# A change to a kernel

A Trainium2 kernel in Tile for eight cores. Each change is traced through the code before it is run; then its result is given, and at the end why.

## The inputs

From the reference program:

~~~python
D_MODEL = 1024
BATCH = 1
SEQ = 512
DEPTH = 2
CHUNK = 64
N_MIXERS = 2
EPS = 1e-6
A_HEADS = 16
A_HEAD_DIM = 64
A_KV_HEADS = 2
A_GROUP = A_HEADS // A_KV_HEADS
A_WINDOW = 128
A_WINDOW_CHUNKS = A_WINDOW // CHUNK
ROPE_THETA = 500000.0
ROPE_DIM = A_HEAD_DIM // 4
A_Q_COLS = A_HEADS * A_HEAD_DIM
A_KV_COLS = A_KV_HEADS * A_HEAD_DIM
A_IN_COLS = A_Q_COLS + 2 * A_KV_COLS
R_HEADS = 4
R_QK_DIM = D_MODEL // R_HEADS
R_V_DIM = 2 * D_MODEL // R_HEADS
R_ROT_BASE = 10000.0
R_QK_COLS = R_HEADS * R_QK_DIM
R_V_COLS = R_HEADS * R_V_DIM
R_IN_COLS = 2 * R_QK_COLS + 2 * R_V_COLS
D_FF = 2816
CONV_WIDTH = 3
N_A_LAYERS = (DEPTH + 1) // 2
N_B_LAYERS = DEPTH // 2
kernel_name = "hybrid_swa_sink_retention_convffn"
_drawn_inputs = setup_float32
def setup_float32(seed: int = 0) -> dict:
    key = jax.random.key(0)
    ks = jax.random.split(key, 14)
    f32 = jnp.float32
    def w(k, shape, fan_in):
        return jax.random.normal(k, shape, f32) * (fan_in ** -0.5)
    return {
        "x": jax.random.normal(ks[0], (BATCH, SEQ, D_MODEL), f32),
        "norm1_g": 1.0 + 0.02 * jax.random.normal(ks[1], (DEPTH, D_MODEL), f32),
        "norm2_g": 1.0 + 0.02 * jax.random.normal(ks[2], (DEPTH, D_MODEL), f32),
        "attn_w_qkv": w(ks[3], (N_A_LAYERS, D_MODEL, A_IN_COLS), D_MODEL),
        "attn_w_o": w(ks[4], (N_A_LAYERS, A_Q_COLS, D_MODEL), A_Q_COLS),
        "attn_q_gain": 1.0 + 0.02 * jax.random.normal(ks[5], (N_A_LAYERS, A_HEAD_DIM), f32),
        "attn_k_gain": 1.0 + 0.02 * jax.random.normal(ks[6], (N_A_LAYERS, A_HEAD_DIM), f32),
        "attn_sinks": 0.5 * jax.random.normal(ks[7], (N_A_LAYERS, A_HEADS), f32),
        "ret_w_in": w(ks[8], (N_B_LAYERS, D_MODEL, R_IN_COLS), D_MODEL),
        "ret_w_o": w(ks[9], (N_B_LAYERS, R_V_COLS, D_MODEL), R_V_COLS),
        "ffn_w_up": w(ks[10], (DEPTH, D_MODEL, 2 * D_FF), D_MODEL),
        "ffn_conv_w": w(ks[11], (DEPTH, CONV_WIDTH, 1, 2 * D_FF), CONV_WIDTH),
        "ffn_conv_b": 0.01 * jax.random.normal(ks[12], (DEPTH, 2 * D_FF), f32),
        "ffn_w_down": w(ks[13], (DEPTH, D_FF, D_MODEL), D_FF),
    }
def setup_float32(seed=0):
    import zlib
    import numpy as np
    out = dict(_drawn_inputs(seed))
    spreads = {}
    factors = {'attn_q_gain': 8.0,
     'attn_k_gain': 8.0,
     'attn_sinks': 8.0,
     'ffn_conv_b': 4.667,
     'norm2_g': 2.923}
    for name, (base, spread) in spreads.items():
        noise = np.random.default_rng([zlib.crc32(name.encode()), seed]).standard_normal(out[name].shape)
        drawn = base * np.exp(spread * noise) if base else spread * noise
        out[name] = __import__('jax').numpy.asarray(drawn.astype(out[name].dtype))
    for name, factor in factors.items():
        out[name] = (out[name] * factor).astype(out[name].dtype)
    return out
def setup_inputs():
    return {k: jnp.asarray(v).astype(jnp.bfloat16) for k, v in setup_float32(0).items()}
~~~

## The kernel

This version passes the check below.

~~~python
import math
import numpy as np
import concourse.bass as bass
from concourse import mybir
BF = mybir.dt.bfloat16
F32 = mybir.dt.float32
F16 = mybir.dt.float16
ALU = mybir.AluOpType
AF = mybir.ActivationFunctionType
AX = mybir.AxisListType
P = 128
T = 512
D = 1024
NH = 2
TH = T // NH
KT = D // P
EPS = 1e-6
C = 8
FF = 2816
FS = FF // C
MP = [128, 128, 96]
SL = [8, 8, 6]
ALL = ("core_a", "core_b", "hbm")
def input_shard_spec():
    return {
        "attn_w_o": (None, None, ALL),
        "ret_w_o": (None, None, ALL),
        "ffn_w_down": (None, None, ALL),
    }
def _host_tables():
    import ml_dtypes
    f = np.float32
    bf = ml_dtypes.bfloat16
    pos = np.arange(T, dtype=f)
    inv = np.power(f(500000.0), -np.arange(8, dtype=f) * f(2.0) / f(16.0)).astype(f)
    ang = pos[:, None] * inv[None, :]
    ca, sa = np.cos(ang).astype(f), np.sin(ang).astype(f)
    arot = np.concatenate([ca, ca, -sa, sa], axis=1)
    arot = arot.reshape(4, P, 32).transpose(1, 0, 2).reshape(P, 128)
    inv = np.power(f(10000.0), -np.arange(128, dtype=f) * f(2.0) / f(256.0)).astype(f)
    ang = inv[:, None] * pos[None, :]
    rc, rs = np.cos(ang), np.sin(ang)
    ident = np.eye(P, dtype=f)
    pairs = np.zeros((P, 4), f)
    for r in range(C):
        pairs[r, r // 2] = 1
    cb = np.concatenate([ident, np.ones((P, P), f), pairs], axis=1).astype(bf)
    rr = np.concatenate([rc, rs], axis=1).astype(bf)
    lg = np.log1p(-np.power(f(2.0), f(-5.0) - np.arange(4, dtype=f))).astype(f)
    s = np.arange(P)[:, None]
    t = np.arange(T)[None, :]
    ok = (s // 64) <= (t // 64)
    dec = np.where(ok[None], np.exp(lg[:, None, None] * np.abs(t - s)[None].astype(f)), 0.0) / 16.0
    return arot.astype(f), cb, rr, dec.astype(f)
def kernel(tc, ins, outs):
    nc = tc.nc
    out = outs[0]
    x = ins["x"]
    arot_np, cb_np, rr_np, dec_np = _host_tables()
    arot_d = nc.inline_tensor(arot_np, name="arot_tab")
    cb_d = nc.inline_tensor(cb_np, name="cb_tab")
    rr_d = nc.inline_tensor(rr_np, name="rr_tab")
    dec_d = nc.inline_tensor(dec_np, name="dec_tab")
    sp, ac = nc.sync, nc.scalar
    V, A, PE = nc.vector, nc.scalar, nc.tensor
    pid_s = sp.partition_id()
    pid_a = ac.partition_id()
    from contextlib import ExitStack
    es = ExitStack()
    with es:
        es.enter_context(tc.manual_schedule(engines={mybir.EngineType.PE}))
        cp = es.enter_context(tc.sbuf_pool(name="cp", bufs=1))
        wk = es.enter_context(tc.sbuf_pool(name="wk", bufs=2))
        early_cm = tc.sbuf_pool(name="early", bufs=1)
        ea = early_cm.__enter__()
        pm = es.enter_context(tc.psum_pool(name="pm", bufs=4))
        pt = es.enter_context(tc.psum_pool(name="pt", bufs=2))
        pst = es.enter_context(tc.psum_pool(name="pst", bufs=1))
        pw = es.enter_context(tc.psum_pool(name="pw", bufs=1))
        def ct(name, shape, dt=BF, tag=None):
            return cp.tile(shape, dt, name=name, tag=tag or name)
        def et(name, shape, dt=BF, bufs=2):
            return ea.tile(shape, dt, name=name, tag=name, bufs=bufs)
        def mm(o, l, r, st, sp_):
            PE.matmul(o, l, r, start=st, stop=sp_)
        wz = ct("wz", [P, 512])
        V.memset(wz[:], 0.0)
        def warm(n, w=512):
            ps = pw.tile([P, 512], F32, name="warm")
            for _ in range(n):
                mm(ps[:, 0:w], wz[:, 0:P], wz[:, 0:w], True, True)
        xt = [et(f"xt{i}", [P, D], bufs=1) for i in range(4)]
        wq = et("wq", [P, KT, 256], bufs=1)
        wo = ct("wo", [P, KT, P])
        cb = ct("cb", [P, 260])
        arot = ct("arot", [P, 4, 32], F32)
        rr = ct("rr", [P, 2, T])
        dec = ct("dec", [P, T], F32)
        xown = ct("xown", [P, 4, P])
        wup = [[ct(f"wup0{ab}", [P, KT, FS]) for ab in range(2)], None]
        wdn = [ct("wdn0", [P, 22, P]), None]
        wri = [ct(f"wri{n}", [P, KT, 256]) for n in range(4)]
        wro = ct("wro", [P, 16, P])
        grow = ct("grow", [11, P])
        crow = ct("crow", [16, FS])
        Gt = ct("Gt", [P, 2, 64])
        sk = ct("sk", [P, 2])
        ident = cb[:, 0:128]
        ones = cb[:, 128:256]
        pairs = cb[0:8, 256:260]
        sp.dma_start(out=cb[:], in_=cb_d[:, :])
        for i in range(2):
            sp.dma_start(out=xt[i][:], in_=x[0, i * P:(i + 1) * P, :])
        wqd = ins["attn_w_qkv"]
        kv_a = pid_a // 4
        ac.dma_start(out=wq[:, :, 0:128], in_=wqd[0, :, bass.ds(pid_a * 128, 128)].rearrange("(k p) c -> p k c", p=P))
        ac.dma_start(out=wq[:, :, 128:192], in_=wqd[0, :, bass.ds(kv_a * 64 + 1024, 64)].rearrange("(k p) c -> p k c", p=P))
        ac.dma_start(out=wq[:, :, 192:256], in_=wqd[0, :, bass.ds(kv_a * 64 + 1152, 64)].rearrange("(k p) c -> p k c", p=P))
        sp.dma_start(out=grow[0:8, :], in_=ins["norm1_g"][0, :].rearrange("(k c) -> k c", c=P))
        for i in range(2, 4):
            sp.dma_start(out=xt[i][:], in_=x[0, i * P:(i + 1) * P, :])
        sp.dma_start(out=Gt[:, 0, :], in_=ins["attn_q_gain"][0:1, :].broadcast_to([P, 64]))
        sp.dma_start(out=Gt[:, 1, :], in_=ins["attn_k_gain"][0:1, :].broadcast_to([P, 64]))
        sp.dma_start(out=arot[:], in_=arot_d[:, :].rearrange("p (t c) -> p t c", c=32))
        sp.dma_start(out=sk[:], in_=ins["attn_sinks"][0:1, bass.ds(pid_s * 2, 2)].broadcast_to([P, 2]))
        sp.dma_start(out=wo[:], in_=ins["attn_w_o"][0].rearrange("(p k) c -> p k c", p=P))
        sp.dma_start(out=xown[:], in_=x[0, :, bass.ds(pid_s * 128, 128)].rearrange("(t p) c -> p t c", p=P))
        sp.dma_start(out=grow[8:9, :], in_=ins["norm2_g"][0:1, bass.ds(pid_s * 128, 128)])
        sp.dma_start(out=grow[9:10, :], in_=ins["norm1_g"][1:2, bass.ds(pid_s * 128, 128)])
        sp.dma_start(out=grow[10:11, :], in_=ins["norm2_g"][1:2, bass.ds(pid_s * 128, 128)])
        def load_up(l):
            for ab in range(2):
                sp.dma_start(out=wup[l][ab][:],
                             in_=ins["ffn_w_up"][l, :, bass.ds(pid_s * FS + ab * FF, FS)].rearrange("(k p) c -> p k c", p=P))
        def load_down(l):
            src = ins["ffn_w_down"][l].rearrange("(r q) c -> r q c", r=C)
            for j in range(3):
                sp.dma_start(out=wdn[l][:, 8 * j:8 * j + SL[j], :],
                             in_=src[:, j * P:j * P + MP[j], :].rearrange("r (p a) c -> r p a c", p=16))
        load_up(0)
        for l in range(2):
            for ab in range(2):
                r0 = l * 8 + ab * 4
                sp.dma_start(out=crow[r0:r0 + 3, :], in_=ins["ffn_conv_w"][l, :, 0, bass.ds(pid_s * FS + ab * FF, FS)])
                sp.dma_start(out=crow[r0 + 3:r0 + 4, :], in_=ins["ffn_conv_b"][l:l + 1, bass.ds(pid_s * FS + ab * FF, FS)])
        load_down(0)
        wrd = ins["ret_w_in"]
        hd_s = pid_s // 2
        def gate(dst, src):
            V.tensor_copy(dst, src)
        def load_ri(n, src):
            gate(wri[n][0:1, 0, 0:1], src)
            off = [hd_s * 256, hd_s * 256 + 1024, pid_s * 256 + 2048, pid_s * 256 + 4096][n]
            sp.dma_start(out=wri[n][:], in_=wrd[0, :, bass.ds(off, 256)].rearrange("(k p) c -> p k c", p=P))
        def load_ro(src):
            gate(rr[0:1, 0, 0:1], src)
            gate(dec[0:1, 0:1], src)
            gate(wro[0:1, 0, 0:1], src)
            sp.dma_start(out=rr[:], in_=rr_d[:, :].rearrange("p (a t) -> p a t", a=2))
            sp.dma_start(out=dec[:], in_=dec_d[bass.ds(hd_s, 1), :, :].rearrange("o p t -> (o p) t"))
            sp.dma_start(out=wro[:], in_=ins["ret_w_o"][0].rearrange("(k p) c -> p k c", p=P))
        warm(11)
        tg = pt.tile([P, 16], BF, name="tr")
        PE.transpose(tg[:, 0:8], grow[0:8, :], ident[0:8, 0:8])
        gc1 = ct("gc1", [P, 8], F32)
        V.tensor_copy(gc1[:], tg[:, 0:8])
        nsk = ct("nsk", [P, 2], F32)
        skf = ct("skf", [P, 2], F32)
        epsc = ct("epsc", [P, 1], F32)
        V.memset(epsc[:], EPS)
        wqs = et("wqs", [P, KT, 256], F16, bufs=1)
        id16 = ct("id16", [P, P], F16)
        go = ct("go", [P, NH, KT, TH])
        gx = [ct("gx0", [P, NH, C, TH]), ct("gx1", [P, NH, C, TH]), None]
        gst = [ct(f"gst{i}", [C, NH, TH]) for i in range(4)]
        gh = [ct("gh0", [P, NH, 22, TH], tag="gh"), None]
        late = {}
        groups = [list(range(8))]
        cc = None
        sems = []
        def open_cc(shared, n):
            nonlocal cc
            cm = tc.collective(replica_groups=groups, shared_outs=shared, sems=n)
            cc = cm.__enter__()
            sems[:] = list(cc.sems)
            return cm
        cm1 = open_cc([go[:], gx[0][:], gx[1][:], gst[0][:], gst[1][:], gh[0][:]], 16)
        def send(dst, src, pat, **kw):
            s = sems.pop(0)
            inc = cc.remote_dma_broadcast_einops(dst, src, remote_sem=s, repeat=pat, **kw)
            return s, inc, dst
        def recv(tok):
            s, inc, dst = tok
            cc.wait_inc(s, inc, acquire=[dst])
        xT = et("xT", [P, KT, T], bufs=1)
        qkT = et("qkT", [P, 2, T], F16, bufs=1)
        Vo = et("Vo", [P, 4, 64], bufs=1)
        Ve = et("Ve", [P, 5, 64], bufs=1)
        V.memset(Ve[:, 0, :], 0.0)
        x1 = ct("x1", [P, T], F32, tag="x1")
        x2 = ct("x2", [P, T], F32)
        x3b = ct("x3b", [P, T])
        u = [ct("u0", [P, 6, T + 2], tag="u"), None]
        V.memset(u[0][:, :, 0:2], 0.0)
        kr = ct("kr", [P, 2, T])
        vr = ct("vr", [P, 4, 256])
        g32 = ct("g32", [P, 3], F32)
        cw = ct("cw", [P, 3, 16], F32)
        I32 = mybir.dt.int32
        def rsqrt(o, a, n, eps):
            xe = wk.tile([P, n], F32, name=f"rq_x{n}")
            y = wk.tile([P, n], F32, name=f"rq_y{n}")
            z = wk.tile([P, n], F32, name=f"rq_z{n}")
            V.tensor_scalar(xe[:], a, eps, None, ALU.add)
            V.tensor_scalar(y[:].bitcast(I32), xe[:].bitcast(I32), 1, None, ALU.logical_shift_right)
            V.tensor_scalar(y[:].bitcast(I32), y[:].bitcast(I32), -1.0, 1594946424.6, ALU.mult, ALU.add)
            V.tensor_tensor(z[:], y[:], y[:], ALU.mult)
            V.tensor_tensor(z[:], z[:], xe[:], ALU.mult)
            V.scalar_tensor_tensor(z[:], z[:], -2.25337891, z[:], ALU.add, ALU.mult)
            V.scalar_tensor_tensor(o, z[:], 2.28256865, y[:], ALU.add, ALU.mult)
        ss = et("ss", [P, 4], F32, 1)
        rsv = et("rsv", [P, 4], F32, 1)
        sb = et("sb", [P, 4], F32, 1)
        qbs = [et("qb", [P, 2, 4, 64], F16) for _ in range(2)]
        pqs = [None] * 4
        def at_x(tt):
            junk = et("junk", [P, D], BF, 1)
            A.activation(junk[:], xt[tt][:], AF.Square, accum_out=ss[:, tt:tt + 1])
            tr = pt.tile([P, KT, P], BF, name="tr")
            for k in range(KT):
                PE.transpose(tr[:, k, :], xt[tt][:, k * P:(k + 1) * P], ident)
            V.tensor_copy(xT[:, 0:4, tt * P:(tt + 1) * P], tr[:, 0:4, :])
            A.copy(xT[:, 4:8, tt * P:(tt + 1) * P], tr[:, 4:8, :])
        def at_st(tt):
            A.activation(rsv[:, tt:tt + 1], ss[:, tt:tt + 1], AF.Ln, scale=1.0 / D, bias=epsc[:])
            A.activation(rsv[:, tt:tt + 1], rsv[:, tt:tt + 1], AF.Exp, scale=-0.5)
            V.tensor_scalar(sb[:, tt:tt + 1], ss[:, tt:tt + 1], 64 * EPS / D, 64 * EPS * EPS, ALU.mult, ALU.add)
        def at_qkv(tt):
            if tt % 2 == 0:
                pqs[tt // 2] = pm.tile([P, 2, 256], F32, name="mm")
            pq = pqs[tt // 2][:, tt % 2, :]
            for k in range(KT):
                mm(pq, xT[:, k, tt * P:(tt + 1) * P], wqs[:, k, :], k == 0, k == KT - 1)
        def at_norm(tt):
            h, i = tt // 2, tt % 2
            pq, qb = pqs[h][:, i, :], qbs[h]
            sq = et("sq", [P, 3, 64], F32)
            A.activation(sq[:].rearrange("p a d -> p (a d)"), pq[:, 0:192], AF.Square)
            s3 = et("s3", [P, 3], F32)
            V.tensor_reduce(s3[:], sq[:], AX.X, ALU.add)
            r3 = et("r3", [P, 3], F32)
            A.activation(r3[:], s3[:], AF.Ln, bias=sb[:, tt:tt + 1])
            A.activation(r3[:], r3[:], AF.Exp, scale=-0.5)
            A.mul(Vo[:, tt, :], pq[:, 192:256], rsv[:, tt:tt + 1])
            A.mul(Ve[0:64, tt, :], pq[0:64, 192:256], rsv[0:64, tt:tt + 1])
            A.mul(Ve[64:128, tt + 1, :], pq[64:128, 192:256], rsv[64:128, tt:tt + 1])
            for a in range(4):
                b = min(a, 2)
                V.scalar_tensor_tensor(qb[:, i, a, :], pq[:, b * 64:b * 64 + 64], r3[:, b:b + 1], Gt[:, b // 2, :], ALU.mult, ALU.mult)
            t1 = et("t1", [P, 4, 16], F32)
            t2 = et("t2", [P, 4, 16], F32)
            ar = lambda c, n: arot[:, tt, c:c + n].unsqueeze(1).broadcast_to([P, 4, n])
            V.tensor_tensor(t1[:], qb[:, i, :, 0:16], ar(0, 16), ALU.mult)
            V.tensor_tensor(t2[:, :, 0:8], qb[:, i, :, 8:16], ar(16, 8), ALU.mult)
            V.tensor_tensor(t2[:, :, 8:16], qb[:, i, :, 0:8], ar(24, 8), ALU.mult)
            V.tensor_tensor(qb[:, i, :, 0:16], t1[:], t2[:], ALU.add)
        ps_ = [None, None]
        def at_score(h):
            qb = qbs[h]
            tr = pt.tile([P, 2, 2, P], F16, name="tr")
            for i in range(2):
                for a in range(2):
                    PE.transpose(tr[:, a, i, :], qb[:, i, 2 * a:2 * a + 2, :].rearrange("p a d -> p (a d)"), id16[:])
            A.copy(qkT[:, :, h * TH:(h + 1) * TH], tr[:].rearrange("p a i t -> p a (i t)"))
            mx = et("mx", [P, 2, 2], F32)
            nm = et("nm", [P, 2, 2], F32)
            sm = et("sm", [P, 2, 2], F32)
            ex = et("ex", [P, 2, 2], F32)
            p_ = et("p", [P, 2, 2, P], BF)
            scs = []
            for hd in range(2):
                s_ = pm.tile([P, 2, P], F32, name="mm")
                scs.append(s_)
                q0, k0 = qkT[hd * 64:hd * 64 + 64, 0, :], qkT[hd * 64:hd * 64 + 64, 1, :]
                for i in range(2):
                    t0 = (2 * h + i) * P
                    mm(s_[64:128, i, :], q0[:, t0 + 64:t0 + 128], k0[:, t0:t0 + 128], True, True)
                    mm(s_[0:64, i, 0:64], q0[:, t0:t0 + 64], k0[:, t0:t0 + 64], True, True)
                    if t0 == 0:
                        V.memset(s_[0:64, i, 64:128], -1e30)
                    else:
                        mm(s_[0:64, i, 64:128], q0[:, t0:t0 + 64], k0[:, t0 - 64:t0], True, True)
            for hd in range(2):
                s_ = scs[hd]
                V.tensor_reduce(mx[:, hd, :], s_[:], AX.X, ALU.max)
                V.tensor_scalar(nm[:, hd, :], mx[:, hd, :], -8.0, nsk[:, hd:hd + 1], ALU.mult, ALU.min)
                for i in range(2):
                    A.activation(p_[:, hd, i, :], s_[:, i, :], AF.Exp, bias=nm[:, hd, i:i + 1], scale=8.0,
                                 accum_out=sm[:, hd, i:i + 1])
                A.activation(ex[:, hd, :], nm[:, hd, :], AF.Exp, bias=skf[:, hd:hd + 1])
                V.tensor_tensor(sm[:, hd, :], sm[:, hd, :], ex[:, hd, :], ALU.add)
                V.reciprocal(sm[:, hd, :], sm[:, hd, :])
                for i in range(2):
                    V.tensor_scalar(p_[:, hd, i, :], p_[:, hd, i, :], sm[:, hd, i:i + 1], None, ALU.mult)
            ps_[h] = p_
        def at_out(h):
            p_ = ps_[h]
            tr = pt.tile([P, 2, 2, P], BF, name="tr")
            for hd in range(2):
                for i in range(2):
                    PE.transpose(tr[:, hd, i, :], p_[:, hd, i, :], ident)
            pT = et("pT", [P, 2, 2, P], BF)
            V.tensor_copy(pT[:], tr[:])
            po = pm.tile([P, 2, P], F32, name="mm")
            for hd in range(2):
                o = po[hd * 64:hd * 64 + 64, :, :]
                for i in range(2):
                    tt = 2 * h + i
                    mm(o[:, i, 64:128], Vo[:, tt, :], pT[:, hd, i, 64:128], True, True)
                    mm(o[:, i, 0:64], Ve[:, tt, :], pT[:, hd, i, 0:64], True, True)
            oT = wk.tile([P, TH], BF, name="oT")
            A.copy(oT[:], po[:].rearrange("p i t -> p (i t)"))
            return send(go[:, h, :, :], oT[:], "R (p a) f -> S (R p) a f", sizes={"p": 16}), oT
        def x_update(h, ps, xprev, xpg, xn, gi, sti, gnext=None):
            sl = slice(h * TH, (h + 1) * TH)
            pay = wk.tile([P, TH], BF, name="pay")
            if xprev is None:
                A.activation(pay[:], ps[:], AF.Copy, scale=g32[:, gi:gi + 1])
            else:
                V.scalar_tensor_tensor(pay[:], ps[:], g32[:, gi:gi + 1], xpg[:], ALU.mult, ALU.add)
            t_x = send(gx[gi][:, h, :, :], pay[:], "R p f -> S p R f")
            if xprev is None:
                V.tensor_copy(xn[:, sl], ps[:])
            else:
                V.tensor_tensor(xn[:, sl], ps[:], xprev[:, sl], ALU.add)
            sq = wk.tile([P, TH], BF, name="sqx")
            A.activation(sq[:], ps[:] if xprev is None else xn[:, sl], AF.Square)
            st = pst.tile([P, TH], F32, name="st")
            mm(st[0:1, :], ones[:, 0:1], sq[:], True, True)
            pay2 = wk.tile([1, TH], BF, name="pay2")
            A.copy(pay2[:], st[0:1, :])
            t_s = send(gst[sti][:, h, :], pay2[:], "R p f -> S (R p) f")
            xg = None
            if gnext is not None:
                xg = wk.tile([P, TH], F32, name="xg")
                A.mul(xg[:], xn[:, sl], g32[:, gnext:gnext + 1])
            return t_x, t_s, xg, pay
        def rstd_of(h, sti, eps, name, sq=False):
            st = pst.tile([P, 2], F32, name="st")
            for i in range(2):
                mm(st[:, i:i + 1], gst[sti][:, h, i * P:(i + 1) * P], ones[0:8, 0:1], True, True)
            n = 2 if sq else 1
            rb = wk.tile([P, n, 2], BF, name=f"rb{n}")
            if sq:
                rt = wk.tile([P, 2], F32, name="rt")
                rsqrt(rt[:], st[:], 2, eps)
                V.tensor_copy(rb[:, 0, :], rt[:])
                V.tensor_tensor(rb[:, 1, :], rt[:], rt[:], ALU.mult)
            else:
                rsqrt(rb[:, 0, :], st[:], 2, eps)
            bc = pst.tile([P, n, TH], F32, name="st")
            for a in range(n):
                for i in range(2):
                    mm(bc[:, a, i * P:(i + 1) * P], rb[:, a, i:i + 1].broadcast_to([P, P]), ident, True, True)
            r = wk.tile([P, n, TH], F32, name=name)
            A.copy(r[:], bc[:])
            return r
        def attn_out(h, tok):
            recv(tok)
            ps = pm.tile([P, TH], F32, name="mm")
            for i in range(2):
                tt = 2 * h + i
                mm(ps[:, i * P:(i + 1) * P], xown[:, tt, :], ident, i == 0, False)
            for k in range(KT):
                mm(ps[:], wo[:, k, :], go[:, h, k, :], False, k == KT - 1)
            return x_update(h, ps, None, None, x1, 0, 0, 1)
        def ffn_up(l, h, toks, gi, sti):
            recv(toks[0])
            recv(toks[1])
            r = None
            res = []
            for j in range(3):
                mp = MP[j]
                hb = None
                bank = pm.tile([P, 2, TH], F32, name="mm")
                for ab in range(2):
                    ps = bank[:, ab, :]
                    for k in range(KT):
                        lh = wup[l][ab][:, k, j * P:j * P + mp]
                        mm(ps[0:mp, :], lh, gx[gi][:, h, k, :], k == 0, k == KT - 1)
                    if j == 0 and ab == 1:
                        r = rstd_of(h, sti, D * EPS, "rstd")[:, 0, :]
                        evac(l, h, 0, 0, ps0, r)
                    ps0 = ps
                    if r is None:
                        continue
                    hb = evac(l, h, j, ab, ps, r)
                res.append(send(gh[l][:, h, 8 * j:8 * j + SL[j], :], hb[0:mp, :], "R (p a) f -> S (R p) a f", sizes={"p": 16}))
            return res
        gas = {}
        def evac(l, h, j, ab, ps, r):
            mp = MP[j]
            uu = u[l][0:mp, j * 2 + ab, :]
            o = 2 + h * TH
            V.tensor_tensor(uu[:, o:o + TH], ps[0:mp, :], r[0:mp], ALU.mult)
            c = lambda tap: cw[0:mp, j, l * 8 + ab * 4 + tap:l * 8 + ab * 4 + tap + 1]
            t = wk.tile([P, TH], F32, name=f"cv{ab}")
            if ab == 0:
                A.mul(t[0:mp, :], uu[:, o:o + TH], c(2))
            else:
                A.activation(t[0:mp, :], uu[:, o:o + TH], AF.Identity, bias=c(3), scale=c(2))
            V.scalar_tensor_tensor(t[0:mp, :], uu[:, o - 1:o - 1 + TH], c(1), t[0:mp, :], ALU.mult, ALU.add)
            t2 = t
            if ab == 1:
                t2 = wk.tile([P, TH], BF, name="cbb")
            V.scalar_tensor_tensor(t2[0:mp, :], uu[:, o - 2:o - 2 + TH], c(0), t[0:mp, :], ALU.mult, ALU.add)
            if ab == 0:
                ga = wk.tile([P, TH], BF, name="ga")
                A.activation(ga[0:mp, :], t2[0:mp, :], AF.Gelu, bias=c(3))
                gas[j] = ga
                return None
            hb = wk.tile([P, TH], BF, name=f"hb{j}")
            V.tensor_tensor(hb[0:mp, :], gas[j][0:mp, :], t2[0:mp, :], ALU.mult)
            return hb
        def ffn_down(l, h, toks, xpg):
            ps = pm.tile([P, TH], F32, name="mm")
            for j in range(3):
                recv(toks[j])
                for k in range(8 * j, 8 * j + SL[j]):
                    mm(ps[:], wdn[l][:, k, :], gh[l][:, h, k, :], k == 0, k == 21)
            return x_update(h, ps, x1, xpg, x2, 1, 1, 2)
        def ret_a(h, toks):
            g_in = gx[1]
            sl = slice(h * TH, (h + 1) * TH)
            r = None
            qr = lt("qr", [P, 2, TH], BF)
            for n in (1, 0):
                raw = lt("rawqk", [P, 2, TH], BF)
                bank = pm.tile([P, 2, TH], F32, name="mm")
                for m in range(2):
                    for k in range(KT):
                        mm(bank[:, m, :], wri[n][:, k, m * P:(m + 1) * P], g_in[:, h, k, :], k == 0, k == KT - 1)
                if r is None:
                    r = rstd_of(h, 1, D * EPS, "rstd2", True)
                for m in range(2):
                    V.tensor_tensor(raw[:, m, :], bank[:, m, :], r[:, n, :], ALU.mult)
                co, si = rr[:, 0, sl], rr[:, 1, sl]
                dst = [qr[:, 0, :], qr[:, 1, :]] if n == 0 else [kr[:, 0, sl], kr[:, 1, sl]]
                ta = lt("rta", [P, 2, TH], BF)
                tb = lt("rtb", [P, 2, TH], BF)
                V.tensor_tensor(ta[:], raw[:], co.unsqueeze(1).broadcast_to([P, 2, TH]), ALU.mult)
                V.tensor_tensor(tb[:], raw[:], si.unsqueeze(1).broadcast_to([P, 2, TH]), ALU.mult)
                V.tensor_tensor(dst[0], ta[:, 0, :], tb[:, 1, :], ALU.subtract)
                V.tensor_tensor(dst[1], ta[:, 1, :], tb[:, 0, :], ALU.add)
            bank = pm.tile([P, 2, TH], F32, name="mm")
            for i in range(2):
                tt = 2 * h + i
                ps = bank[:, i, :]
                for k in range(KT):
                    mm(ps, g_in[:, h, k, i * P:(i + 1) * P], wri[2][:, k, :], k == 0, k == KT - 1)
                A.copy(vr[:, tt, :], ps)
            gs = lt("gs", [P, 2, TH], F32)
            th = lt("th", [P, 2, TH], F32)
            bank = pm.tile([P, 2, TH], F32, name="mm")
            for m in range(2):
                ps = bank[:, m, :]
                for k in range(KT):
                    mm(ps, wri[3][:, k, m * P:(m + 1) * P], g_in[:, h, k, :], k == 0, k == KT - 1)
                V.tensor_tensor(gs[:, m, :], ps, r[:, 0, :], ALU.mult)
            A.activation(th[:], gs[:], AF.Tanh, scale=0.5)
            sds = []
            nj = 2 * (h + 1)
            for j in range(nj):
                lo = max(0, j * P - h * TH)
                n = TH - lo
                if j % 2 == 0:
                    bank = pm.tile([P, 2, TH], F32, name="mm")
                ps = bank[:, j % 2, :]
                for m in range(2):
                    mm(ps[:, 0:n], kr[:, m, j * P:(j + 1) * P], qr[:, m, lo:TH], m == 0, m == 1)
                d0 = h * TH + lo - j * P
                sd = lt(f"sd{j}", [P, TH], BF)
                V.tensor_tensor(sd[:, 0:n], ps[:, 0:n], dec[:, d0:d0 + n], ALU.mult)
                sds.append((sd, lo, n))
            V.scalar_tensor_tensor(gs[:], th[:], 1.0, gs[:], ALU.add, ALU.mult)
            pay = lt("payr", [P, 2, TH], BF)
            sq = lt("sqo", [P, 2, TH], BF)
            bank = pm.tile([P, 2, TH], F32, name="mm")
            for m in range(2):
                ps = bank[:, m, :]
                for j in range(nj):
                    sd, lo, n = sds[j]
                    mm(ps[:, lo:TH], vr[:, j, m * P:(m + 1) * P], sd[:, 0:n], j == 0, j == nj - 1)
                A.activation(sq[:, m, :], ps, AF.Square)
                V.scalar_tensor_tensor(pay[:, m, :], gs[:, m, :], 0.5 * math.sqrt(512.0), ps, ALU.mult, ALU.mult)
            tok_g = send(late["gr"][:, h, :, :, :], pay[:], "R p m f -> S p R m f")
            st = pst.tile([P, TH], F32, name="st")
            for m in range(2):
                mm(st[0:1, :], ones[:, 0:1], sq[:, m, :], m == 0, m == 1)
            pay2 = wk.tile([1, TH], BF, name="pay2")
            A.copy(pay2[:], st[0:1, :])
            tok_s = send(gst[2][:, h, :], pay2[:], "R p f -> S (R p) f")
            return tok_g, tok_s
        def ret_out(h, toks, xpg):
            recv(toks[1])
            st = pst.tile([P, 2, 4], F32, name="st")
            for i in range(2):
                mm(st[:, i, :], gst[2][:, h, i * P:(i + 1) * P], pairs, True, True)
            rt = wk.tile([P, 2, 4], F32, name="rt8")
            rsqrt(rt[:].rearrange("p i a -> p (i a)"), st[:].rearrange("p i a -> p (i a)"), 8, 512 * EPS)
            recv(toks[0])
            accs = []
            for i in range(2):
                acc = None
                bank = pm.tile([P, 4, P], F32, name="mm")
                for hp in range(2):
                    ps = bank[:, 2 * hp:2 * hp + 2, :]
                    for e in range(2):
                        for k in range(4):
                            kk = (hp * 2 + e) * 4 + k
                            mm(ps[:, e, :], late["gr"][:, h, kk // 2, kk % 2, i * P:(i + 1) * P], wro[:, kk, :], k == 0, k == 3)
                    for e in range(2):
                        a = hp * 2 + e
                        nx = wk.tile([P, P], BF if a == 3 else F32, name="racb" if a == 3 else "rac")
                        if acc is None:
                            V.tensor_scalar(nx[:], ps[:, e, :], rt[:, i, a:a + 1], None, ALU.mult)
                        else:
                            V.scalar_tensor_tensor(nx[:], ps[:, e, :], rt[:, i, a:a + 1], acc[:], ALU.mult, ALU.add)
                        acc = nx
                accs.append(acc)
            ps = pm.tile([P, TH], F32, name="mm")
            for i in range(2):
                mm(ps[:, i * P:(i + 1) * P], accs[i][:], ident, True, True)
            res = x_update(h, ps, x2, xpg, late["x3"], 2, 3)
            sl = slice(h * TH, (h + 1) * TH)
            A.copy(x3b[:, sl], late["x3"][:, sl])
            return res
        def final(h, toks):
            pss = [pm.tile([P, P], F32, name="mm") for _ in range(2)]
            for i in range(2):
                tt = 2 * h + i
                mm(pss[i][:], x3b[:, tt * P:(tt + 1) * P], ident, True, False)
            for j in range(2):
                recv(toks[j])
                for i in range(2):
                    for k in range(8 * j, 8 * j + 8):
                        mm(pss[i][:], gh[1][:, h, k, i * P:(i + 1) * P], wdn[1][:, k, :], False, False)
            recv(toks[2])
            for i in range(2):
                tt = 2 * h + i
                for k in range(16, 22):
                    mm(pss[i][:], gh[1][:, h, k, i * P:(i + 1) * P], wdn[1][:, k, :], False, k == 21)
                fo = wk.tile([P, P], BF, name="fo")
                V.tensor_copy(fo[:], pss[i][:])
                tok = send(late["gf"][:, tt, :, :], fo[:], "R p f -> S p R f")
                recv(tok)
                sp.dma_start(out=out[0, tt * P:(tt + 1) * P, :], in_=late["gf"][:, tt, :, :].rearrange("p r f -> p (r f)"))
        H2 = range(NH)
        V.tensor_copy(id16[:], ident)
        at_x(0)
        for k in range(KT):
            V.tensor_scalar(wqs[:, k, :], wq[:, k, :], gc1[:, k:k + 1], None, ALU.mult)
        at_x(1)
        at_st(0)
        at_st(1)
        at_qkv(0)
        at_norm(0)
        at_qkv(1)
        at_norm(1)
        V.tensor_scalar(nsk[:], sk[:], -1.0, None, ALU.mult)
        V.tensor_copy(skf[:], sk[:])
        at_x(2)
        at_x(3)
        at_st(2)
        at_st(3)
        at_qkv(2)
        at_norm(2)
        at_qkv(3)
        at_norm(3)
        at_score(0)
        at_score(1)
        tg = pt.tile([P, 16], BF, name="tr")
        PE.transpose(tg[:, 0:11], grow[0:11, :], ident[0:11, 0:11])
        V.tensor_scalar(g32[:], tg[:, 8:11], 32.0, None, ALU.mult)
        tg = pt.tile([P, 3, 16], BF, name="tr")
        for j in range(3):
            PE.transpose(tg[0:MP[j], j, :], crow[:, j * P:j * P + MP[j]], ident[0:16, 0:16])
        V.tensor_copy(cw[:, 0:2, :], tg[:, 0:2, :])
        V.tensor_copy(cw[0:96, 2, :], tg[0:96, 2, :])
        a = [None, None]
        a[0], oT = at_out(0)
        load_ri(1, oT[0:1, 0:1])
        load_ri(0, oT[0:1, 0:1])
        a[1], oT = at_out(1)
        load_ri(2, oT[0:1, 0:1])
        early_cm.__exit__(None, None, None)
        la = es.enter_context(tc.sbuf_pool(name="late", bufs=1))
        def lt(name, shape, dt=BF, bufs=2):
            return la.tile(shape, dt, name=name, tag=name, bufs=bufs)
        wup[1] = [lt(f"wup1{ab}", [P, KT, FS], bufs=1) for ab in range(2)]
        wdn[1] = lt("wdn1", [P, 22, P], bufs=1)
        b = [None, None]
        b[0] = attn_out(0, a[0])
        load_ri(3, b[0][3][0:1, 0:1])
        b[1] = attn_out(1, a[1])
        load_ro(b[1][3][0:1, 0:1])
        c = [ffn_up(0, h, b[h], 0, 0) for h in H2]
        d = [ffn_down(0, h, c[h], b[h][2]) for h in H2]
        for h in H2:
            recv(d[h][0])
            recv(d[h][1])
        cm1.__exit__(None, None, None)
        for t_ in (*wup[1], wdn[1]):
            gate(t_[0:1, 0, 0:1], d[1][3][0:1, 0:1])
        load_up(1)
        load_down(1)
        late["gr"] = ct("gr", [P, NH, C, 2, TH])
        late["gf"] = ct("gf", [P, 4, C, P], tag="go")
        gx[2] = ct("gx2", [P, NH, C, TH], tag="gx0")
        gh[1] = ct("gh1", [P, NH, 22, TH], tag="gh")
        late["x3"] = ct("x3", [P, T], F32, tag="x1")
        u[1] = ct("u1", [P, 6, T + 2], tag="u")
        V.memset(u[1][:, :, 0:2], 0.0)
        cm2 = open_cc([late["gr"][:], late["gf"][:], gx[2][:], gst[2][:], gst[3][:], gh[1][:]], 18)
        es.callback(lambda: cm2.__exit__(None, None, None))
        e = [None, None]
        g = [None, None]
        i = [None, None]
        e[0] = ret_a(0, d[0])
        e[1] = ret_a(1, d[1])
        g[0] = ret_out(0, e[0], d[0][2])
        g[1] = ret_out(1, e[1], d[1][2])
        i[0] = ffn_up(1, 0, g[0], 2, 3)
        i[1] = ffn_up(1, 1, g[1], 2, 3)
        final(0, i[0])
        final(1, i[1])
~~~

## The check

Each version is built for the chip and then run in the instruction-level simulator with its race detector on. The run must end, and the outputs must be finite and agree with the reference within bounds. A version can fail by a data race, a semaphore race, a deadlock, NaN or inf, wrong values, a read of memory that it has not written, or a refusal by the build. The simulator fills memory that was never written with NaN and refuses most reads of bytes that still belong to an earlier tile. Tile gives a tile its slot at its first write; tiles of one tag take their slots in the order in which the code first writes them, while other ready work may be reordered; a deadlock over slots is found when the kernel is built. The race detector takes semaphore waits and drains, with what follows from them, as order. Queue order serves between TensorE's matmuls and transposes, except in the row-tile case below; on another engine it does not order a compute instruction's write after an earlier compute instruction's read, whatever the distance. It also counts as data races, when nothing orders them, two engines on one PSUM bank and 32-partition quadrant, reads included; two matmuls from different row tiles of one tiling mode into one bank and quadrant; and two Pool instructions in which different Q7 cores both read or both write the same 16 partitions, the cores being counted from each operand's start partition. A wait on an engine's compute instruction covers its earlier compute instructions. Most reads of SBUF or PSUM bytes last written under another tensor's name are refused, padding included.

## Change 1, to the kernel above

~~~diff
--- before.py
+++ after.py
@@ -62,7 +62,7 @@
     rr_d = nc.inline_tensor(rr_np, name="rr_tab")
     dec_d = nc.inline_tensor(dec_np, name="dec_tab")
     sp, ac = nc.sync, nc.scalar
-    V, A, PE = nc.vector, nc.scalar, nc.tensor
+    V, A, PE, G = nc.vector, nc.scalar, nc.tensor, nc.gpsimd
     pid_s = sp.partition_id()
     pid_a = ac.partition_id()
     from contextlib import ExitStack
@@ -166,8 +166,6 @@
         V.tensor_copy(gc1[:], tg[:, 0:8])
         nsk = ct("nsk", [P, 2], F32)
         skf = ct("skf", [P, 2], F32)
-        epsc = ct("epsc", [P, 1], F32)
-        V.memset(epsc[:], EPS)
         wqs = et("wqs", [P, KT, 256], F16, bufs=1)
         id16 = ct("id16", [P, P], F16)
         go = ct("go", [P, NH, KT, TH])
@@ -232,9 +230,9 @@
             V.tensor_copy(xT[:, 0:4, tt * P:(tt + 1) * P], tr[:, 0:4, :])
             A.copy(xT[:, 4:8, tt * P:(tt + 1) * P], tr[:, 4:8, :])
         def at_st(tt):
-            A.activation(rsv[:, tt:tt + 1], ss[:, tt:tt + 1], AF.Ln, scale=1.0 / D, bias=epsc[:])
-            A.activation(rsv[:, tt:tt + 1], rsv[:, tt:tt + 1], AF.Exp, scale=-0.5)
-            V.tensor_scalar(sb[:, tt:tt + 1], ss[:, tt:tt + 1], 64 * EPS / D, 64 * EPS * EPS, ALU.mult, ALU.add)
+            G.tensor_scalar(sb[:, tt:tt + 1], ss[:, tt:tt + 1], 64 * EPS / D, 64 * EPS * EPS, ALU.mult, ALU.add)
+            G.tensor_scalar(rsv[:, tt:tt + 1], ss[:, tt:tt + 1], 1.0 / D, EPS, ALU.mult, ALU.add)
+            G.tensor_scalar(rsv[:, tt:tt + 1], rsv[:, tt:tt + 1], -0.5, None, ALU.pow)
         def at_qkv(tt):
             if tt % 2 == 0:
                 pqs[tt // 2] = pm.tile([P, 2, 256], F32, name="mm")
@@ -249,8 +247,7 @@
             s3 = et("s3", [P, 3], F32)
             V.tensor_reduce(s3[:], sq[:], AX.X, ALU.add)
             r3 = et("r3", [P, 3], F32)
-            A.activation(r3[:], s3[:], AF.Ln, bias=sb[:, tt:tt + 1])
-            A.activation(r3[:], r3[:], AF.Exp, scale=-0.5)
+            G.tensor_scalar(r3[:], s3[:], sb[:, tt:tt + 1], -0.5, ALU.add, ALU.pow)
             A.mul(Vo[:, tt, :], pq[:, 192:256], rsv[:, tt:tt + 1])
             A.mul(Ve[0:64, tt, :], pq[0:64, 192:256], rsv[0:64, tt:tt + 1])
             A.mul(Ve[64:128, tt + 1, :], pq[64:128, 192:256], rsv[64:128, tt:tt + 1])
~~~

### Trace

1. The diff, in order.
   - Engine aliases: `G = nc.gpsimd` is added. No buffer is touched.
   - Setup: the tile `epsc` ([P,1] F32, pool `cp`) and its `V.memset` are deleted.
   - `at_st`: two ScalarE activations (`Ln`, `Exp`) and one VectorE `tensor_scalar` become three Pool `tensor_scalar` instructions on `ss`, `sb` and `rsv` (each [P,4] F32, pool `early`, one slot).
   - `at_norm`: two activations on `r3` become one Pool `tensor_scalar` reading `s3` and `sb`, with ops `add`, `pow`. Tags `s3` and `r3` keep two slots each and shape [P,3] F32.
   - No PSUM bank, explicit semaphore or DMA is altered.

2. Names. Does `G` collide with another binding, or does a reader of `epsc` survive? The tile `Gt` is a different name. The later single-letter lists are `a`, `b`, `c`, `d`, `e`, `g` and `i`, in lower case, so `G` is bound once. `epsc` was read only as `bias=epsc[:]` in the removed `Ln` line. The other epsilons are immediates: `rstd_of(h, sti, D * EPS, ...)` and `rsqrt(..., 8, 512 * EPS)`. Both parts close.

3. Values in `at_st`. `sb` keeps its formula: ss · 64·EPS/D + 64·EPS². The old `rsv` was exp(−0.5·ln(ss/1024 + 1e-6)). The new one first writes ss·(1/1024) + 1e-6 into column `tt`, then raises that column to −0.5 in place, and its second operator is None. Mathematically these agree. `ss` is a sum of squares of 1024 normal values, so about 1024; the base is near 1 and the power near 1. There is no zero or negative base, and the epsilon keeps it positive in any case.

4. Values in `at_norm`. The old form was ln(s3 + sb), then exp(−0.5·). The new call is `G.tensor_scalar(r3[:], s3[:], sb[:, tt:tt + 1], -0.5, ALU.add, ALU.pow)`. Could the operand order be inverted, giving (−0.5) to the power of s3? The convention is visible in `V.tensor_scalar(nm[:, hd, :], mx[:, hd, :], -8.0, nsk[:, hd:hd + 1], ALU.mult, ALU.min)`: the first scalar goes with the first op, the second with the second. `V.tensor_scalar(xe[:], a, eps, None, ALU.add)` shows the form with one op. The tensor is therefore the left operand and the result is (s3 + sb)^−0.5. An inverted base would need a reverse flag, and none is given.
   For scale: `wqs` is W·gain unnormalised, `s3` sums 64 squares, and 64·(mean + eps) multiplied out gives the same 64·EPS·(ss/D + EPS) term that `sb` holds. The factor 8 left over from 64 is untouched, since `scale=8.0` in the score activation stays.

5. Legality on Pool. All operands (`ss`, `sb`, `rsv`, `s3`, `r3`) are SBUF tiles from `early`, allocated through `et`. PSUM `pq` is not an operand of any `G` line: its square goes through `A.activation(sq...)` and `s3` is reduced into SBUF by VectorE. The Trainium skill forbids Pool any PSUM access (PSUM rule 3), and that is kept.
   Dtypes are F32 throughout, and every operand column starts at a multiple of 4 bytes. The pointer scalar `sb[:, tt:tt + 1]` is [P,1] beside an immediate −0.5. Is `pow` available to Pool's `tensor_scalar`? The Trainium skill does not say. It describes Pool as Q7 cores running a software loop per instruction, so nothing fixed in the datapath excludes it, but no line proves it. This remains a residual risk of refusal.

6. Pool to Pool order. The second line writes `rsv[:, tt]`, and the third reads and rewrites the same bytes. `sb[:, tt]` is written by the first and read by the Pool line in `at_norm(tt)`. The Trainium skill warns that consecutive Pool instructions are no barrier between different Q7 cores. Every operand here spans 128 partitions from start partition 0, so core k handles 16k..16k+15 for inputs and outputs alike; a value is read by the core that wrote it. The check's cross-core Pool rule is not met, because no instruction has an operand with another start partition. Data dependencies are also tracked per tile access by Tile, which emits the required waits, in-place use included.

7. Cross-engine order, `at_st`. For `tt` = 0: `A.activation(junk..., accum_out=ss[:, 0:1])` writes `ss`; Pool reads it twice. For `tt` = 3 the same happens at column 3. The producer is traced before the consumer: `at_x(0)`, `at_x(1)`, `at_st(0)`, `at_st(1)`, later `at_x(2)`, `at_x(3)`, `at_st(2)`, `at_st(3)`. So each column is written before it is read, and no NaN fill is consumed.
   The readers `A.mul(Vo...)`, and the `Ve` lines with `rsv[0:64]` and `rsv[64:128]`, now wait on Pool rather than following ScalarE's own `Exp`. Those are ordinary tile dependencies.

8. Slots of `s3` and `r3`, two each. `at_norm(0)` and `(1)` take slots 0 and 1. `at_norm(2)` needs slot 0 again: `V.tensor_reduce(s3)` must wait for Pool's read of the first `s3`; Pool's write of the third `r3` must wait for the four VectorE reads of the first `r3`. Can these form a circle? The chain in `at_norm(0)` is ScalarE `sq`, VectorE `s3`, Pool `r3`, VectorE `qb`; none of it depends on tile 2. For `tt` = 3 the predecessor is `tt` = 1 by the same rule. The circle does not exist.
   Pool's other possible work includes sends of the collective. The first is in `at_out(0)`, traced after `at_norm(3)` and fed by the scores of `at_score(0)`. Whatever queue carries it, nothing earlier in Pool waits for a peer's data.

9. Exit of `early`. `early_cm.__exit__` now releases tiles whose last accessors include Pool instructions. `late` tiles first written afterwards wait on releases that depend on all accessors. No Pool read of `sb` or `s3` occurs after the exit.

10. Shared port and space. VectorE and Pool may contend for the shared SBUF interface, which the Trainium skill describes as a lock that blocks rather than corrupts; this affects time only. Space falls by the `epsc` tile and nothing grows.

11. Neighbours of the removed `Ln` and `Exp`. ScalarE keeps `Square`, `Exp`, `Gelu`, `Tanh` and copies elsewhere; no table was relied on by hand. No explicit wait belonged to the deleted lines.

12. Weighing. The arithmetic is equal, every read has an earlier writer, all Pool operands share start partition 0, and no slot cycle arises. The riskiest new access is the in-place `rsv` pair on Pool, closed by same-core partitions plus Tile's tracked dependency. The one open matter is whether `pow` is accepted on Pool, which would be a refusal by the build. The forecast is a pass.

Verdict before the run: it passes the check (chance of passing: 85 in 100).

### Result

The version was refused by the build.

~~~text
AssertionError: tensor_scalar on nc.gpsimd: op0=pow and op1=bypass must each be one of bypass, add, subtract, mult, max, min, is_equal, is_gt, is_ge, is_le, is_lt, the Pool engine's TENSOR_SCALAR op set (neuron-cc: NCC_IXCG966 "Instruction engine check failed (Pool)"; a bit-vector op pair is a Vector-engine-only form there, NCC_IBIR766). not_equal and the bit-vector ops run on nc.vector.tensor_scalar; divide, pow, mod and abs_max on neither engine's tensor_scalar
~~~

## Trying a fix

Step 5 of the trace left this open as a residual risk. The message settles it: op0=pow with op1=bypass is the third line of `at_st`, whose second operator is None, and NCC_IXCG966 bars `pow` from Pool. The `ALU.pow` in `at_norm` has the same slip. The message rules `pow` out of VectorE's `tensor_scalar` too, so both powers need another form.

~~~diff
--- before.py
+++ after.py
@@ -233,5 +233,5 @@
             G.tensor_scalar(sb[:, tt:tt + 1], ss[:, tt:tt + 1], 64 * EPS / D, 64 * EPS * EPS, ALU.mult, ALU.add)
             G.tensor_scalar(rsv[:, tt:tt + 1], ss[:, tt:tt + 1], 1.0 / D, EPS, ALU.mult, ALU.add)
-            G.tensor_scalar(rsv[:, tt:tt + 1], rsv[:, tt:tt + 1], -0.5, None, ALU.pow)
+            rsqrt(rsv[:, tt:tt + 1], rsv[:, tt:tt + 1], 1, 0.0)
         def at_qkv(tt):
             if tt % 2 == 0:
@@ -248,5 +248,6 @@
             V.tensor_reduce(s3[:], sq[:], AX.X, ALU.add)
             r3 = et("r3", [P, 3], F32)
-            G.tensor_scalar(r3[:], s3[:], sb[:, tt:tt + 1], -0.5, ALU.add, ALU.pow)
+            G.tensor_scalar(r3[:], s3[:], sb[:, tt:tt + 1], None, ALU.add)
+            rsqrt(r3[:], r3[:], 3, 0.0)
             A.mul(Vo[:, tt, :], pq[:, 192:256], rsv[:, tt:tt + 1])
             A.mul(Ve[0:64, tt, :], pq[0:64, 192:256], rsv[0:64, tt:tt + 1])
~~~

Pool keeps only `mult` and `add`, both in the printed set, and the roots use the `rsqrt` helper that the passing kernel already runs on VectorE. Its bases are positive, and its approximation error should be small beside the float16 rounding of `qb`. Six new small tags in `wk` with two slots each add well under 1 KiB per partition. Risks left are Pool's pointer scalar, and the score accuracy under gains scaled by 8. A pass is likely. Chance of passing: 87 in 100.

The patched version passed the check.

The run confirms that the build accepts the patched version and that it passes; it was not run on a chip. The patch cures the fault but gives up part of the change: both roots move from Pool to VectorE. "bars `pow` from Pool" is too wide, since the message speaks only of `tensor_scalar`. No other printed line uses `ALU.pow`. The pass does not measure the approximation error, and no run tested the two hunks separately.

## Why change 1 failed

The rule comes from the build's message, not from a skill page: each op of a `tensor_scalar` on Pool must belong to that instruction's listed set. Before the change these lines were protected because no `tensor_scalar` in the kernel took a power. ScalarE formed both inverse roots with `Ln` and `Exp`, and no compute instruction was written for Pool.

On a chip. The build refuses this version, so no program exists and nothing reaches a chip.

The trace in hindsight. Step 5 asked the deciding question, "Is `pow` available to Pool's `tensor_scalar`?", and left it open. It then leaned on Pool being a software loop, so that "nothing fixed in the datapath excludes it". Flexible cores do not mean that every op is accepted in every instruction form; the build judges the engine and the form together. Step 12 named the matter as open but still forecast a pass, and the verdict put its chance at 85 in 100.

The printed code gave a warning: every `tensor_scalar` in the original kernel uses `mult`, `add`, `min` or a shift. That kernel takes its inverse roots through `Ln` and `Exp` or through the bit trick in `rsqrt`, and the patched version relies on the latter. So `pow` was a new op on a newly used engine, with nothing printed to support it. The exact op set had to be known from the build's rule.

To carry over. When a change moves arithmetic to the Pool engine's `tensor_scalar`, check each of its two ops against that instruction's own op set; `pow` is not in it, nor in that of VectorE's `tensor_scalar`.
